# A change to a kernel

A Trainium2 kernel in Tile. Each change is traced through the code before it is run; then its result is given, and at the end why.

## The inputs

From the reference program:

~~~python
D_MODEL = 2048
BATCH = 1
SEQ = 256
DEPTH = 2
HEAD_DIM = 64
N_Q_HEADS = 16
N_KV_HEADS = 4
Q_PER_KV = N_Q_HEADS // N_KV_HEADS
ATTN_WIDTH = N_Q_HEADS * HEAD_DIM
KV_WIDTH = N_KV_HEADS * HEAD_DIM
WINDOW = 128
BLOCK = 128
ROPE_THETA = 10000.0
SGU_GROUPS = 8
SGU_GROUP_DIM = 128
SGU_WIDTH = SGU_GROUPS * SGU_GROUP_DIM
CHUNK = 128
N_BRANCHES = 2
D_FF = ((-(-8 * D_MODEL // 3) + 255) // 256) * 256
IN_WIDTH = ATTN_WIDTH + 2 * KV_WIDTH + 2 * SGU_WIDTH + N_BRANCHES * D_MODEL
EPS = 1e-6
kernel_name = "hybrid_gated_swa_sgu_block"
_drawn_inputs = setup_inputs
def setup_inputs(seed: int = 0) -> dict:
    key = jax.random.key(seed)
    ks = jax.random.split(key, 17)
    D = D_MODEL
    def nrm(k, shape, scale):
        return jax.random.normal(k, shape, jnp.float32) * scale
    return {
        "x": nrm(ks[0], (BATCH, SEQ, D), 1.0),
        "mix_norm": 1.0 + nrm(ks[1], (DEPTH, D), 0.02),
        "w_in": nrm(ks[2], (DEPTH, D, IN_WIDTH), D ** -0.5),
        "q_norm": 1.0 + nrm(ks[3], (DEPTH, HEAD_DIM), 0.02),
        "k_norm": 1.0 + nrm(ks[4], (DEPTH, HEAD_DIM), 0.02),
        "sinks": nrm(ks[5], (DEPTH, N_Q_HEADS), 0.5),
        "sgu_ln_g": 1.0 + nrm(ks[6], (DEPTH, SGU_WIDTH), 0.02),
        "sgu_ln_b": nrm(ks[7], (DEPTH, SGU_WIDTH), 0.02),
        "w_spatial": nrm(ks[8], (DEPTH, SGU_GROUPS, CHUNK, CHUNK), 0.5 * CHUNK ** -0.5),
        "b_spatial": 1.0 + nrm(ks[9], (DEPTH, SGU_GROUPS, CHUNK), 0.02),
        "w_attn_branch": nrm(ks[10], (DEPTH, ATTN_WIDTH, D), ATTN_WIDTH ** -0.5),
        "w_sgu_branch": nrm(ks[11], (DEPTH, SGU_WIDTH, D), SGU_WIDTH ** -0.5),
        "w_out": nrm(ks[12], (DEPTH, D, D), D ** -0.5),
        "ffn_norm": 1.0 + nrm(ks[13], (DEPTH, D), 0.02),
        "w_gate": nrm(ks[14], (DEPTH, D, D_FF), D ** -0.5),
        "w_up": nrm(ks[15], (DEPTH, D, D_FF), D ** -0.5),
        "w_down": nrm(ks[16], (DEPTH, D_FF, D), D_FF ** -0.5),
    }
def setup_inputs(seed=0):
    import zlib
    import numpy as np
    out = dict(_drawn_inputs(seed))
    spreads = {}
    factors = {'mix_norm': 4.044,
     'q_norm': 8.0,
     'k_norm': 8.0,
     'sinks': 197.044,
     'sgu_ln_g': 24.456,
     'sgu_ln_b': 24.146,
     'b_spatial': 5.525,
     'ffn_norm': 10.292}
    for name, (base, spread) in spreads.items():
        noise = np.random.default_rng([zlib.crc32(name.encode()), seed]).standard_normal(out[name].shape)
        drawn = base * np.exp(spread * noise) if base else spread * noise
        out[name] = __import__('jax').numpy.asarray(drawn.astype(out[name].dtype))
    for name, factor in factors.items():
        out[name] = (out[name] * factor).astype(out[name].dtype)
    return out
~~~

## The kernel

This version passes the check below. Parts that the changes do not touch are left out, as marked.

~~~python
from contextlib import ExitStack
import concourse.bass as bass
import concourse.tile as tile
from concourse import mybir
from concourse.masks import make_identity
from concourse._compat import with_exitstack
F32 = mybir.dt.float32
F32R = mybir.dt.float32r
AF = mybir.ActivationFunctionType
ALU = mybir.AluOpType
AX = mybir.AxisListType
P = 128
NT = 2
S = P * NT
D = 2048
DEPTH = 2
HD = 64
NQ = 16
NKV = 4
QW = NQ * HD
KVW = NKV * HD
G = 8
SW = G * P
FF = 5632
CW = 512
NCH = D // CW
EPS = 1e-6
B = 32
CW2 = 2 * CW
N_WARM = 8
N_RAW = 4
N_HIGH = 6
N_LOW = 5
N_BIG = 24
G_WAIT = 5
Q_FIRST = 15
Q_STEP = 4
LOAD_BY = (1, 1, 2, 3)
ROUNDS = ((0, 1, 2, 3), (4, 5, 6, 7), (8, 9, 10))
M_OUT, M_FFN, M_DOWN = 1, 1, 1
GELU_A = 0.044715
GELU_C = 0.7978845608028654
@with_exitstack
def hybrid_trunk(ctx: ExitStack, tc: tile.TileContext, x, mix_norm, w_in, q_norm, k_norm, sinks,
                 sgu_ln_g, sgu_ln_b, w_spatial, b_spatial, w_attn_branch, w_sgu_branch, w_out,
                 ffn_norm, w_gate, w_up, w_down, cosine, sine, out):
    nc = tc.nc
    const = ctx.enter_context(tc.tile_pool(name="const", bufs=1))
    lay = ctx.enter_context(tc.tile_pool(name="lay", bufs=1))
    big = ctx.enter_context(tc.tile_pool(name="big", bufs=N_BIG))
    wraw = ctx.enter_context(tc.tile_pool(name="wraw", bufs=N_RAW))
    wsum = ctx.enter_context(tc.tile_pool(name="wsum", bufs=1))
    whigh = ctx.enter_context(tc.tile_pool(name="whigh", bufs=N_HIGH))
    wlow = ctx.enter_context(tc.tile_pool(name="wlow", bufs=N_LOW))
    tmp = ctx.enter_context(tc.tile_pool(name="tmp", bufs=4))
    small = ctx.enter_context(tc.tile_pool(name="small", bufs=3))
    ps_acc = ctx.enter_context(tc.tile_pool(name="ps_acc", bufs=1, space=bass.MemoryType.PSUM))
    ps_at = ctx.enter_context(tc.tile_pool(name="ps_at", bufs=3, space=bass.MemoryType.PSUM))
# ... lines 59 to 62 left out
    def nm(s):
        uid[0] += 1
        return f"{s}_{uid[0]}"
    def slot(shape, dt=F32, name="s"):
        return big.tile(shape, dt, tag="s4", name=nm(name))
    def temp(shape=(P, CW), name="t"):
        return tmp.tile(list(shape), F32, tag="t2", name=nm(name))
    def tiny(n, name, bufs=None):
        return small.tile([P, n], F32, tag=f"{name}{n}", name=nm(name), bufs=bufs)
    O_KV, O_U, O_V, O_GATE = QW, QW + 2 * KVW, QW + 2 * KVW + SW, QW + 2 * KVW + 2 * SW
    NF = FF // CW
    PRODUCTS = ("11", "t1", "t2", "22", "t3", "21", "t4")
    class Job:
        def __init__(self, cols, units=None, m=0):
            self.cols = cols
            self.wide = cols[0].shape[1] == CW2
            self.pair = self.wide or len(cols) == 2
            self.units = units if units is not None else list(range(cols[0].shape[0] // CW))
            self.m = m
            self.steps = []
    jobs, loads, parts = [], [], []
    def load_of(job, u, h=None):
        ks = slice(u * CW, (u + 1) * CW) if h is None else slice(u * CW + h * 2 * P, u * CW + (h + 1) * 2 * P)
        loads.append((job, [c[ks, :].rearrange("(k p) n -> p k n", p=P) for c in job.cols]))
        return len(loads) - 1
    def add_job(cols, units=None, m=0):
        job = Job(cols, units, m)
        jobs.append(job)
        held = {}
        for u in job.units[:m]:
            held[u] = load_of(job, u, 0), load_of(job, u, 1)
        for i, name in enumerate(PRODUCTS if m else ()):
            for n, u in enumerate(job.units[:m]):
                a, b = held[u]
                v = {"11": (a, 0), "12": (a, 1), "21": (b, 0), "22": (b, 1), "new": (f"sum{len(jobs)}_{u}", 0)}
                dst, one, two = {"11": ("11", 0, 0), "22": ("22", 0, 0), "21": ("21", 0, 0),
                                 "t1": ("new", "12", "11"), "t2": ("11", "22", "new"),
                                 "t3": ("12", "22", "12"), "t4": ("new", "21", "11")}[name]
                parts.append((v[dst], one and (v[one], v[two]), b))
                job.steps.append((name, u, n == m - 1))
        for u in job.units[m:]:
            if not job.pair:
                a = load_of(job, u)
                for h in range(2):
                    parts.append(((a, h), None, a))
                    job.steps.append(("whole", u, (h, 0)))
            else:
                for h in range(2):
                    a = load_of(job, u, h)
                    for c in range(2):
                        parts.append(((a, c), None, a))
                        job.steps.append(("whole", u, (h, c)))
    for l in range(DEPTH):
        wl = w_in[l]
        for o in (0, None)[::-1 if l == 0 else 1]:
            add_job([wl[:, o:o + CW2] if o is not None else wl[:, O_KV:O_KV + CW]])
        for o in (O_V, O_U, O_GATE, O_GATE + CW2):
            add_job([wl[:, o:o + CW2]])
        for o in (0, CW2):
            add_job([w_attn_branch[l, :, o:o + CW2]])
        for o in (0, CW2):
            add_job([wl[:, O_GATE + D + o:O_GATE + D + o + CW2]])
            add_job([w_sgu_branch[l, :, o:o + CW2]])
        for o in (0, CW2):
            add_job([w_out[l, :, o:o + CW2]], m=M_OUT)
        for fs in ROUNDS:
            for f in fs[::2]:
                if f + 1 < NF:
                    for w in (w_gate, w_up):
                        add_job([w[l, :, f * CW:(f + 2) * CW]], m=M_FFN)
                else:
                    add_job([w[l, :, f * CW:(f + 1) * CW] for w in (w_gate, w_up)], m=M_FFN)
            for o in (0, CW2):
                add_job([w_down[l, :, o:o + CW2]], units=list(fs), m=M_DOWN)
    last_use = {}
    for i, (dst, total, newest) in enumerate(parts):
        for n in (dst[0], newest, *(w[0] for w in total or ())):
            last_use[n] = i
    class Stream:
        def __init__(self):
            self.raws, self.sums = [], {}
            self.highs, self.parts = [], []
            self.summed = 0
            self.at = 0
        def load(self):
            while len(self.raws) < len(loads):
                n = len(self.raws) - N_RAW
                if n >= 0 and last_use[n] >= len(self.parts):
                    return
                self.fetch()
        def fetch(self):
            job, srcs = loads[len(self.raws)]
            raw = wraw.tile([P, 2 * CW2], F32, tag="raw", name=nm("raw"))
# ... lines 156 to 172 left out
        def raw(self, at):
            n, j = at
            if isinstance(n, int):
                return self.raws[n][j]
            if n not in self.sums:
                self.sums[n] = wsum.tile([P, 2, CW], F32, tag="sum", name=nm("sum"))
            return self.sums[n]
        def pieces(self, i):
            return [slice(0, 1), slice(1, 2)] if i < 2 else [slice(0, 2)]
        def add(self):
            dst, total, _ = parts[self.summed]
            self.summed += 1
            if total:
                nc.vector.tensor_tensor(out=self.raw(dst), in0=self.raw(total[0]), in1=self.raw(total[1]),
                                        op=ALU.subtract)
        def high(self):
            i = len(self.highs)
            raw = self.raw(parts[i][0])
            hi = whigh.tile([P, 2, CW], F32R, tag="hi", name=nm("whi"))
            for k in self.pieces(i):
                nc.scalar.activation(hi[:, k, :], raw[:, k, :], AF.Copy)
            self.highs.append(hi)
        def low(self):
            i = len(self.parts)
            raw, hi = self.raw(parts[i][0]), self.highs[i]
            lo = wlow.tile([P, 2, CW], F32R, tag="lo", name=nm("wlo"))
            for k in self.pieces(i):
                nc.vector.tensor_tensor(out=lo[:, k, :], in0=raw[:, k, :], in1=hi[:, k, :].bitcast(F32),
                                        op=ALU.subtract)
            self.parts.append((hi, lo))
        def fill(self, upto):
            n = len(parts)
            while True:
                if len(self.highs) < min(upto + 1, n) and self.summed > len(self.highs):
                    self.high()
                elif len(self.parts) < min(upto, n) and len(self.highs) > len(self.parts):
                    self.low()
                elif self.summed < min(upto + 2, n):
                    self.add()
                else:
                    break
            self.load()
        def next(self):
            self.fill(self.at + min(N_LOW, 1 + self.at))
            self.at += 1
            return self.parts[self.at - 1]
    stream = Stream()
    steps = []
    slot_no = [0]
    coming = []
    def after(n, fn):
        steps.append((slot_no[0] + n, fn))
    def soon(fn):
        coming.append(fn)
    def flush():
        while coming:
            coming.pop(0)()
    def tick(n=1, first=None):
        slot_no[0] += n
        if first is not None:
            first()
        due = [s for s in steps if s[0] <= slot_no[0]]
        steps[:] = [s for s in steps if s[0] > slot_no[0]]
        for _, fn in sorted(due, key=lambda s: s[0]):
            fn()
    xs = const.tile([P, NT, D], F32, name="xs")
# ... lines 239 to 246 left out
    ident = const.tile([P, P], F32, name="ident")
# ... lines 248 to 250 left out
    table = const.tile([P, 1], F32, name="table")
    nc.scalar.activation(table, warm[:, :1], AF.Copy)
    pw_ = ps_at.tile([P, P], F32, tag="at", name="pwarm")
    for i in range(N_WARM):
        nc.tensor.matmul(pw_, warm, warm, start=True, stop=True)
    pf = ps_at.tile([P, CW], F32, tag="at", name="pf")
    nc.tensor.transpose(pf[:, :16], first_rows, ident[:16, :16])
    first_cols = const.tile([P, 16], F32, name="first_cols")
    nc.vector.tensor_copy(first_cols, pf[:, :16])
    neg_half = const.tile([P, 24], F32, name="neg_half")
    nc.gpsimd.memset(neg_half, -0.5)
    def bcast(dst, row):
        nc.gpsimd.dma_start(dst, row.unsqueeze(0).to_broadcast([P, row.shape[0]]))
    def rsqrt(dst, src, n):
        nc.gpsimd.tensor_tensor(out=dst, in0=src, in1=neg_half[:, :n], op=ALU.pow)
    banks = [0, 1, 2, 3, 4]
    job_no = [0]
    def acc(b):
        return ps_acc.tile([P, CW], F32, tag=f"acc{b}", name=nm("acc"))
    def three(ps, a, b, hi, lo, first, last):
        nc.tensor.matmul(ps, a, hi, start=first, stop=False, skip_group_check=True)
        nc.tensor.matmul(ps, a, lo, start=False, stop=False, skip_group_check=True)
        nc.tensor.matmul(ps, b, hi, start=False, stop=last, skip_group_check=True)
    def run(units, done):
        job = jobs[job_no[0]]
        job_no[0] += 1
        held = {}
        begun = set()
        n = 4 if job.pair else 2
        own = [acc(b) for b in banks[:n]]
        if job.m:
            a, e, x, y = own
            ps = [[x, y], [e, a]]
            banks[:] = [banks[4], banks[2], banks[3], banks[1], banks[0]]
            into = {"11": a, "t1": e, "t2": a, "22": e, "t3": a, "21": x, "t4": y}
            begun = {id(x), id(y)}
        else:
            ps = [own[2 * c:2 * c + 2] for c in range(n // 2)]
            banks[:] = banks[n:] + banks[:n]
        left = [sum(1 for s in job.steps if s[0] == "whole" and s[2][1] == c) for c in range(len(ps))]
        def kept(name, src):
            held[name] = temp(name=name)
            nc.scalar.activation(held[name], src, AF.Copy)
        for n, (name, u, at) in enumerate(job.steps):
            hi, lo = stream.next()
            flush()
            unit = units[u]
            if name != "whole":
                p = into[name]
                for k in range(2):
                    ah, al = unit.block(name, k)
                    three(p, ah, al, hi[:, k, :], lo[:, k, :], id(p) not in begun, at and k == 1)
                    begun.add(id(p))
                if at:
                    if name == "11":
                        nc.scalar.activation(x, a, AF.Copy)
                    elif name == "t1":
                        kept("p5", e)
                    elif name == "t2":
                        kept("u2", a)
                    elif name == "t3":
                        nc.scalar.activation(y, a, AF.Copy)
                    elif name == "t4":
                        nc.vector.tensor_tensor(out=e, in0=e, in1=held["u2"], op=ALU.add)
                        nc.vector.tensor_tensor(out=a, in0=a, in1=held["p5"], op=ALU.add)
                if n < len(job.steps) - 1:
                    tick(0.5)
                continue
            h, c = at
            left[c] -= 1
            for t in range(NT):
                p = ps[c][t]
                for kk in range(2):
                    k = 2 * h + kk
                    three(p, unit.hi[:, k, t * P:(t + 1) * P], unit.lo[:, k, t * P:(t + 1) * P], hi[:, kk, :], lo[:, kk, :],
                          id(p) not in begun, left[c] == 0 and kk == 1)
                    begun.add(id(p))
            tick(1, (lambda: done(c, ps[c])) if left[c] == 0 else None)
            if stream.at == len(parts):
                flush()
    class Unit:
        def __init__(self, sums):
            self.hi = slot([P, 4, S], F32R, "uh")
            self.lo = slot([P, 4, S], F32R, "ul")
            if sums:
                self.shi = slot([P, 4, 2, P], F32R, "sh")
                self.slo = slot([P, 4, 2, P], F32R, "sl")
        def block(self, name, k):
            if name in ("11", "21", "t4"):
                kk, t = {"11": (k, 0), "21": (2 + k, 0), "t4": (2 + k, 1)}[name]
                return tuple(w[:, kk, t * P:(t + 1) * P] for w in (self.hi, self.lo))
            i = {"t1": 0, "t2": 1, "t3": 2, "22": 3}[name]
            return self.shi[:, i, k, :], self.slo[:, i, k, :]
    def flat(v):
        return v.rearrange("p a b -> p (a b)") if len(v.shape) == 3 else v.rearrange("p a b c -> p (a b c)")
    def gathered(dst, src):
        blk = slot([P, 4, 4, NT, B], name="blk")
        for t in range(NT):
            nc.vector.transpose(blk[:, :, :, t, :].rearrange("p j k c -> p k j c"),
                                src[:, t, :].rearrange("p (k j c) -> p k j c", j=4, c=B))
        ov = dst.rearrange("p k (t i c) -> p i (k t) c", t=NT, c=B)
        for i in range(4):
            for j in range(4):
                nc.gpsimd.dma_start(ov[j * B:(j + 1) * B, i],
                                  blk[i * B:(i + 1) * B, j].rearrange("p k t c -> p (k t) c"))
    def transposed(units, c, src, scale=None, cols=None, on_pe=False, sums=False, at_once=False):
        unit = Unit(sums)
        def scaled(k):
            return (scale or 1.0) if cols is None else cols[:, k:k + 1]
        def highs(k0, n, src_t):
            step = n if cols is None else 1
            for k in range(0, n, step):
                nc.scalar.activation(unit.hi[:, k0 + k:k0 + k + step, :], src_t[:, k:k + step, :], AF.Copy,
                                     scale=scaled(k0 + k))
        def lows(k0, n, src_t):
            step = n if cols is None else 1
            for k in range(0, n, step):
                kk = slice(k0 + k, k0 + k + step)
                nc.vector.scalar_tensor_tensor(
                    out=flat(unit.lo[:, kk, :]), in0=flat(src_t[:, k:k + step, :]), scalar=scaled(k0 + k),
                    in1=flat(unit.hi[:, kk, :].bitcast(F32)), op0=ALU.mult, op1=ALU.subtract)
        def low(hi, lo, full):
            nc.vector.tensor_tensor(out=flat(lo), in0=flat(full), in1=flat(hi.bitcast(F32)), op=ALU.subtract)
        def ready():
            units[c] = unit
        def combined(f, n):
            s4 = slot([P, 4, 2, P], name="sums")
            a11, a12, a21, a22 = (f[:, 2 * h:2 * h + 2, t * P:(t + 1) * P] for t in range(2) for h in range(2))
            def first():
                for i, (p, q, op) in enumerate(((a21, a22, ALU.add), (s4[:, 0], a11, ALU.subtract),
                                                (a11, a21, ALU.subtract), (a12, s4[:, 1], ALU.subtract))):
                    nc.vector.tensor_tensor(out=s4[:, i], in0=p, in1=q, op=op)
                nc.scalar.activation(unit.hi, f, AF.Copy)
            def second():
                low(unit.hi, unit.lo, f)
                nc.scalar.activation(unit.shi, s4, AF.Copy)
            def third():
                low(unit.shi, unit.slo, s4)
                ready()
            for i, fn in enumerate((first, second, third)):
                after(n + i, fn)
        if on_pe:
            pts = []
            for b in range(2):
                pt = ps_at.tile([P, 2, S], F32, tag="at", name=nm("pt"))
                for kk in range(2):
                    k = 2 * b + kk
                    for t in range(NT):
                        nc.tensor.transpose(pt[:, kk, t * P:(t + 1) * P], src[:, t, k * P:(k + 1) * P], ident)
                highs(2 * b, 2, pt)
                pts.append(pt)
            def rest():
                for b in range(2):
                    lows(2 * b, 2, pts[b])
                ready()
            if at_once:
                rest()
            else:
                after(1, rest)
            return
        tt = slot([P, 4, S], name="tt")
        gathered(tt, src)
        if not sums:
            after(G_WAIT, lambda: highs(0, 4, tt))
            after(G_WAIT + 1, lambda: (lows(0, 2, tt[:, 0:2]), lows(2, 2, tt[:, 2:4]), ready()))
            return
        def scale_all():
            if cols is not None or scale is not None:
                for k in range(4) if cols is not None else (None,):
                    kk = slice(0, 4) if k is None else slice(k, k + 1)
                    nc.scalar.activation(tt[:, kk], tt[:, kk], AF.Copy, scale=scaled(k))
        after(G_WAIT, scale_all)
        combined(tt, G_WAIT + 1)
    class Norm:
        def __init__(self, cols):
            self.cols = cols
            self.ss = [tiny(NCH, f"ss{t}", 2) for t in range(NT)]
            self.units = [None] * NCH
        def squares(self, c):
            for t in range(NT):
                junk = temp(name="junk")
                nc.scalar.activation(junk, xs[:, t, c * CW:(c + 1) * CW], AF.Square,
                                     accum_out=self.ss[t][:, c:c + 1])
        def unit(self, c, on_pe=False, sums=False, at_once=False):
            transposed(self.units, c, xs[:, :, c * CW:(c + 1) * CW], cols=self.cols[:, 4 * c:4 * c + 4],
                       on_pe=on_pe, sums=sums, at_once=at_once)
        def finish(self):
            self.r, self.rh, self.rr = [], [], []
            for t in range(NT):
                v = tiny(1, f"var{t}", 2)
                nc.vector.tensor_reduce(out=v, in_=self.ss[t], axis=AX.X, op=ALU.add)
                nc.vector.tensor_scalar(out=v, in0=v, scalar1=1.0 / D, scalar2=EPS, op0=ALU.mult, op1=ALU.add)
                r_ = tiny(1, f"rstd{t}", 2)
                rsqrt(r_, v, 1)
                self.r.append(r_)
            def rest():
                for t in range(NT):
                    rh = tiny(1, f"rhalf{t}", 2)
                    nc.vector.tensor_scalar(out=rh, in0=self.r[t], scalar1=0.5, scalar2=None, op0=ALU.mult)
                    rr = tiny(1, f"rr{t}", 2)
                    nc.vector.tensor_tensor(out=rr, in0=self.r[t], in1=rh, op=ALU.mult)
                    self.rh.append(rh)
                    self.rr.append(rr)
            after(3, rest)
    norm = Norm(first_cols)
    norm.unit(0, True, at_once=True)
    after(1, lambda: norm.unit(1, True, at_once=True))
    after(3, lambda: norm.unit(2, True, at_once=True))
    after(5, lambda: norm.unit(3, True, at_once=True))
    for c in range(NCH):
        after(2 + c, lambda c=c: norm.squares(c))
    after(6, lambda: norm.finish())
    mask = const.tile([P, S], F32, name="mask")
    nc.gpsimd.memset(mask, 0.0)
    nc.gpsimd.affine_select(mask[:, :P], mask[:, :P], pattern=[[1, P]], base=0, channel_multiplier=-1,
                            compare_op=ALU.is_gt, fill=-1e30)
    nc.gpsimd.affine_select(mask[:, P:], mask[:, P:], pattern=[[-1, P]], base=0, channel_multiplier=1,
                            compare_op=ALU.is_ge, fill=-1e30)
    cs = const.tile([P, NT, HD // 2], F32, name="cs")
    sn = const.tile([P, NT, HD // 2], F32, name="sn")
    nc.gpsimd.dma_start(cs, cosine.rearrange("(t p) h -> p t h", p=P))
    nc.gpsimd.dma_start(sn, sine.rearrange("(t p) h -> p t h", p=P))
    NB = DEPTH * D // P
    NV = 2 * NB + DEPTH * G
    vrows = slot([NV, P], name="vrows")
    nc.gpsimd.dma_start(vrows[:NB, :], mix_norm.rearrange("l (k p) -> (l k) p", p=P))
    nc.gpsimd.dma_start(vrows[NB:2 * NB, :], ffn_norm.rearrange("l (k p) -> (l k) p", p=P))
    nc.gpsimd.dma_start(vrows[2 * NB:, :], b_spatial.rearrange("l g i -> (l g) i"))
    vcols = const.tile([P, NV], F32, name="vcols")
    def mix_cols(l):
        return vcols[:, l * 16:(l + 1) * 16]
    def ffn_cols(l):
        return vcols[:, NB + l * 16:NB + (l + 1) * 16]
    def columns():
        pv = ps_at.tile([P, CW], F32, tag="at", name="pv")
        nc.tensor.transpose(pv[:, :NV], vrows, ident[:NV, :NV])
        nc.vector.tensor_copy(vcols, pv[:, :NV])
    after(11, columns)
    H2 = HD // 2
    class Layer:
        def __init__(self, l):
            self.l = l
            self.wr = [None] * 2
            self.gn = lay.tile([P, 2, HD], F32, tag="gn", name=f"gn{l}")
            bcast(self.gn[:, 0, :], q_norm[l])
            bcast(self.gn[:, 1, :], k_norm[l])
            self.snk = lay.tile([P, NQ], F32, tag="snk", name=f"snk{l}")
            bcast(self.snk, sinks[l])
# ... lines 499 to 513 left out
        def tables(self):
            l, gn = self.l, self.gn
            self.nsnk = lay.tile([P, NQ], F32, tag="nsnk", name=f"nsnk{l}")
# ... lines 517 to 519 left out
            for i in range(2):
                ca = lay.tile([P, NT, 2, H2], F32, tag=f"ca{i}", name=f"ca{l}_{i}")
                sa = lay.tile([P, NT, 2, H2], F32, tag=f"sa{i}", name=f"sa{l}_{i}")
# ... lines 523 to 531 left out
        def spatial(self):
            self.wsT = slot([P, G, P], name="wsT")
            for b in range(2):
                pw = ps_at.tile([P, 4, P], F32, tag="at", name=nm("pw"))
                for g in range(4):
                    nc.tensor.transpose(pw[:, g, :], self.wr[b][:, g, :], ident)
                nc.vector.tensor_copy(self.wsT[:, 4 * b:4 * b + 4, :], pw)
    layer = [None] * DEPTH
    def prepare(l):
        layer[l] = pl = Layer(l)
        after(6, pl.tables)
    def parameters(pl):
        for n, i in ((13, 2), (17, 3), (21, 0), (25, 1)):
            after(n, lambda i=i: pl.fetch(i, nc.sync))
        after(34, pl.spatial)
    class Attention:
        def __init__(self, pl):
            self.pl = pl
            self.qT = [None] * 2
            self.att = [None] * 2
            self.attT = [None] * 2
            self.live = {}
        def rotate(self, src, n, rope, outs, late, then):
            ca, sa = rope
            v3 = src.rearrange("p t (n d) -> p t n d", d=HD)
            sq = slot([P, NT, n, HD], name="sq")
            rq = tiny(NT * n, "rq")
            def squares():
                nc.scalar.activation(sq.rearrange("p t n d -> p t (n d)"), src, AF.Square)
            def norms():
                ssq = tiny(NT * n, "ssq")
                nc.vector.tensor_reduce(out=ssq, in_=sq.rearrange("p t n d -> p (t n) d"), axis=AX.X, op=ALU.add)
                nc.vector.tensor_scalar(out=ssq, in0=ssq, scalar1=1.0 / HD, scalar2=EPS, op0=ALU.mult, op1=ALU.add)
                rsqrt(rq, ssq, NT * n)
            def scaled():
                nc.vector.tensor_tensor(
                    out=v3, in0=v3, op=ALU.mult,
                    in1=rq.rearrange("p (t n) -> p t n", n=n).unsqueeze(3).to_broadcast([P, NT, n, HD]))
            def swapped():
                for hf in range(2):
                    nc.vector.tensor_tensor(
                        out=sq[:, :, :, hf * H2:(hf + 1) * H2], in0=v3[:, :, :, (1 - hf) * H2:(2 - hf) * H2],
                        in1=sa[:, :, hf, :].unsqueeze(2).to_broadcast([P, NT, n, H2]), op=ALU.mult)
            def straight():
                nc.vector.tensor_tensor(
                    out=v3, in0=v3, op=ALU.mult,
                    in1=ca.rearrange("p t a h -> p t (a h)").unsqueeze(2).to_broadcast([P, NT, n, HD]))
            def joined():
                for o in (outs or [v3]):
                    nc.vector.tensor_tensor(out=o, in0=v3, in1=sq, op=ALU.add)
            for i, step in enumerate((squares, norms, None, None, scaled, swapped, straight, joined)):
                if step is not None:
                    after(1 + i + late, step)
            after(9 + late, then)
        def keys(self, kv):
            self.kv = kv
            kd = slot([P, NT, NKV, 2, HD], name="kd")
            self.kT = slot([P, NKV, S], name="kT")
            self.rotate(kv[:, :, :KVW], NKV, self.pl.rope[1], [kd[:, :, :, j, :] for j in range(2)], 0,
                        lambda: gathered(self.kT, kd.rearrange("p t n a d -> p t (n a d)")))
        def queries(self, c, q):
            self.qT[c] = slot([P, 4, S], name="qT")
            self.att[c] = slot([P, NT, CW], name="att")
            self.rotate(q, NQ // 2, self.pl.rope[0], None, 3 * c, lambda: gathered(self.qT[c], q))
        def begin(self):
            n = Q_FIRST
            for c in range(2):
                for t in range(NT):
                    for g in (2 * c, 2 * c + 1):
                        after(n, lambda t=t, g=g: self.scores(t, g))
                        n += Q_STEP
                after(n + 7, lambda c=c: transposed(self.attT, c, self.att[c]))
        def scores(self, t, g):
            nk = P * (t + 1)
            mk = mask[:, P:] if t == 0 else mask
            snk, nsnk = self.pl.snk, self.pl.nsnk
            pr = slot([P, 2, 2, S], name="pr")
            pr4 = pr.rearrange("p i j k -> p (i j) k")
            nm_, es, den, rd = (tiny(4, w) for w in ("negm", "es", "den", "rd"))
            pss = []
            for j in range(2):
                pscore = ps_at.tile([P, 2, S], F32, tag="at", name=nm("psc"))
                for i in range(2):
                    pair = 2 * g + i
                    nc.tensor.matmul(pscore[:, i, :nk],
                                     self.qT[pair // 4][j * HD:(j + 1) * HD, pair % 4, t * P:(t + 1) * P],
                                     self.kT[j * HD:(j + 1) * HD, g, :nk], start=True, stop=True)
                pss.append(pscore)
            def masked():
                for j in range(2):
                    nc.vector.tensor_tensor(out=pr[:, :, j, :nk], in0=pss[j][:, :, :nk],
                                            in1=mk.unsqueeze(1).to_broadcast([P, 2, nk]), op=ALU.add)
                mx = tiny(4, "mx")
                nc.vector.tensor_reduce(out=mx, in_=pr4[:, :, :nk], axis=AX.X, op=ALU.max)
                nc.vector.scalar_tensor_tensor(out=nm_, in0=mx, scalar=-1.0, in1=nsnk[:, 4 * g:4 * g + 4],
                                               op0=ALU.mult, op1=ALU.min)
                nc.vector.tensor_tensor(out=es, in0=nm_, in1=snk[:, 4 * g:4 * g + 4], op=ALU.add)
            def exps():
                nc.scalar.activation(es, es, AF.Exp)
                for h in range(4):
                    nc.scalar.activation(pr4[:, h, :nk], pr4[:, h, :nk], AF.Exp, bias=nm_[:, h:h + 1],
                                         accum_out=den[:, h:h + 1])
            def inverse():
                nc.vector.tensor_tensor(out=den, in0=den, in1=es, op=ALU.add)
                nc.vector.reciprocal(out=rd, in_=den)
            pT = []
            def weights():
                for kb in range(t + 1):
                    pt = ps_at.tile([P, 4, P], F32, tag="at", name=nm("ppt"))
                    for h in range(4):
                        nc.tensor.transpose(pt[:, h, :], pr4[:, h, kb * P:(kb + 1) * P], ident)
                    pT_ = temp((P, 4, P), "pT")
                    nc.scalar.activation(pT_, pt, AF.Copy)
                    pT.append(pT_)
            po = [None]
            def values():
                po[0] = p = ps_at.tile([P, 4, HD], F32, tag="at", name=nm("po"))
                for h in range(4):
                    for kb in range(t + 1):
                        nc.tensor.matmul(p[:, h, :], pT[kb][:, h, :],
                                         self.kv[:, kb, KVW + g * HD:KVW + (g + 1) * HD],
                                         start=kb == 0, stop=kb == t)
            def weighted():
                o = (g % 2) * 256
                nc.vector.tensor_tensor(out=self.att[g // 2][:, t, o:o + 256].rearrange("p (h d) -> p h d", d=HD),
                                        in0=po[0], in1=rd.unsqueeze(2).to_broadcast([P, 4, HD]), op=ALU.mult)
            for n, step in ((1, masked), (2, exps), (4, inverse), (6, weights), (9, values), (10, weighted)):
                after(n, step)
    class Spatial:
        def __init__(self, pl, nrm):
            self.pl, self.nrm = pl, nrm
            self.vt, self.sguT = [None] * 2, [None] * 2
        def gelu(self, ps, dst):
            sq = slot([P, NT, CW], name="sq")
            for t in range(NT):
                nc.scalar.activation(sq[:, t, :], ps[t], AF.Square, scale=self.nrm.r[t])
            def halved():
                for t in range(NT):
                    nc.vector.tensor_scalar(out=dst[:, t, :], in0=ps[t], scalar1=self.nrm.rh[t], scalar2=None,
                                            op0=ALU.mult)
            def inner():
                nc.vector.scalar_tensor_tensor(out=flat(sq), in0=flat(sq), scalar=1.0 / GELU_A, in1=flat(dst),
                                               op0=ALU.add, op1=ALU.mult)
            def tanh():
                nc.scalar.activation(sq, sq, AF.Tanh, scale=2.0 * GELU_C * GELU_A)
            def outer():
                nc.vector.scalar_tensor_tensor(out=flat(dst), in0=flat(sq), scalar=1.0, in1=flat(dst),
                                               op0=ALU.add, op1=ALU.mult)
            soon(halved)
            for i, fn in enumerate((inner, tanh, outer)):
                after(1 + i, fn)
        def v(self, c, ps):
            self.vt[c] = vt = slot([P, NT, CW], name="v")
            self.gelu(ps, vt)
            for t in range(NT):
                after(4 + 3 * t + 6 * c, lambda t=t: self.center(c, t))
        def center(self, c, t):
            vt = self.vt[c]
# ... lines 690 to 695 left out
            ve = tiny(4, "ve")
            nc.vector.tensor_scalar(out=ve, in0=mv2[:, :, 1], scalar1=EPS, scalar2=None, op0=ALU.add)
            rv = tiny(4, "rv")
            rsqrt(rv, ve, 4)
            def normed():
                for g in range(4):
                    nc.vector.tensor_scalar(out=vt[:, t, g * P:(g + 1) * P], in0=vt[:, t, g * P:(g + 1) * P],
                                            scalar1=mv[:, 2 * g:2 * g + 1], scalar2=rv[:, g:g + 1],
                                            op0=ALU.subtract, op1=ALU.mult)
                sl = slice(c * CW, (c + 1) * CW)
                nc.vector.tensor_tensor(out=vt[:, t, :], in0=vt[:, t, :], in1=self.pl.lng[:, sl], op=ALU.mult)
                nc.vector.tensor_tensor(out=vt[:, t, :], in0=vt[:, t, :], in1=self.pl.lnb[:, sl], op=ALU.add)
            after(2, normed)
        def u(self, c, ps):
            ut = slot([P, NT, CW], name="u")
            self.gelu(ps, ut)
            for b in range(2):
                after(12 + 3 * b + 6 * c, lambda b=b: self.mix(c, b, ut))
            after(19 + 6 * c, lambda: transposed(self.sguT, c, ut))
        def mix(self, c, b, ut):
            pg = ps_at.tile([P, 2, NT, P], F32, tag="at", name=nm("psg"))
            for i in range(2):
                g = 4 * c + 2 * b + i
                o = (2 * b + i) * P
                nc.tensor.matmul(pg[:, i], self.pl.wsT[:, g, :], self.vt[c][:, :, o:o + P], start=True, stop=True)
            def gated():
                for i in range(2):
                    g = 4 * c + 2 * b + i
                    o = (2 * b + i) * P
                    u = ut[:, :, o:o + P]
                    bc = 2 * NB + G * self.pl.l + g
                    nc.vector.scalar_tensor_tensor(out=u, in0=pg[:, i], scalar=vcols[:, bc:bc + 1], in1=u,
                                                   op0=ALU.add, op1=ALU.mult)
            after(1, gated)
    def residual(units, nxt, sums, out_at=None):
        for j in range(0, NCH, 2):
            def done(c, ps, j=j):
                o = j + c
                soon(lambda: added(o, ps))
                if nxt is not None:
                    after(1, lambda: nxt.unit(o, on_pe=o == 2, sums=sums and o == 0))
                    after(2, lambda: nxt.squares(o))
                    if o == NCH - 1:
                        after(4, lambda: nxt.finish())
            def added(o, ps):
                for t in range(NT):
                    n = 2 if out_at is not None and o == NCH - 1 else 1
                    w = CW // n
                    for i in range(n):
                        sl = slice(o * CW + i * w, o * CW + (i + 1) * w)
                        nc.vector.tensor_tensor(out=xs[:, t, sl], in0=ps[t][:, i * w:(i + 1) * w], in1=xs[:, t, sl],
                                                op=ALU.add)
                        if out_at is not None:
                            eng = nc.sync if i == 0 else nc.scalar
                            eng.dma_start(out_at[0, t * P:(t + 1) * P, sl], xs[:, t, sl])
            run(units, done)
    prepare(0)
    for l in range(DEPTH):
        pl = layer[l]
        parameters(pl)
        kv = slot([P, NT, CW], name="kv")
        qs = [slot([P, NT, CW], name="q") for _ in range(2)]
        att, spa = Attention(pl), Spatial(pl, norm)
        def scaled_into(dst, ps):
            for t in range(NT):
                nc.vector.tensor_scalar(out=dst[:, t, :], in0=ps[t], scalar1=norm.r[t], scalar2=None, op0=ALU.mult)
        def kv_done(c, ps):
            soon(lambda: scaled_into(kv, ps))
            att.keys(kv)
            if l:
                att.begin()
        def q_done(c, ps):
            soon(lambda: scaled_into(qs[c], ps))
            att.queries(c, qs[c])
            if c == 1 and not l:
                att.begin()
        for done in (kv_done, q_done)[::-1 if l else 1]:
            run(norm.units, done)
        run(norm.units, spa.v)
        run(norm.units, spa.u)
        ga, gb, mT = [None] * NCH, [None] * NCH, [None] * NCH
        def gate(dst, j):
            def done(c, ps):
                dst[j + c] = slot([P, NT, CW], name="gate")
                for t in range(NT):
                    nc.scalar.activation(dst[j + c][:, t, :], ps[t], AF.Tanh, scale=norm.rh[t])
            run(norm.units, done)
        def branch(dst, j, units, then=None):
            def done(c, ps):
                d = dst[j + c]
                def gated():
                    for t in range(NT):
                        nc.vector.scalar_tensor_tensor(out=d[:, t, :], in0=d[:, t, :], scalar=1.0, in1=ps[t],
                                                       op0=ALU.add, op1=ALU.mult)
                        if then is not None:
                            then(j + c, t)
                soon(gated)
                if then is not None:
                    after(1, lambda: transposed(mT, j + c, ga[j + c], scale=0.5, on_pe=j + c == 2,
                                                sums=M_OUT and j + c == 0))
            run(units, done)
        def merge(j, t):
            nc.vector.tensor_tensor(out=ga[j][:, t, :], in0=ga[j][:, t, :], in1=gb[j][:, t, :], op=ALU.add)
        for j in (0, 2):
            gate(ga, j)
        for j in (0, 2):
            branch(ga, j, att.attT)
        for j in (0, 2):
            gate(gb, j)
            branch(gb, j, spa.sguT, merge)
        norm = Norm(ffn_cols(l))
        residual(mT, norm, M_FFN)
        nxt = Norm(mix_cols(l + 1)) if l + 1 < DEPTH else None
        for i, fs in enumerate(ROUNDS):
            hid, hT = {}, {}
            def gate_done(f, ps):
                hid[f] = a = slot([P, NT, CW], name="hid")
                for t in range(NT):
                    nc.scalar.activation(a[:, t, :], ps[t], AF.Tanh, scale=norm.rh[t])
                def gated():
                    for t in range(NT):
                        th = a[:, t, :]
                        nc.vector.scalar_tensor_tensor(out=th, in0=th, scalar=1.0, in1=ps[t], op0=ALU.add, op1=ALU.mult)
                soon(gated)
            def up_done(f, ps):
                a = hid[f]
                def upped():
                    for t in range(NT):
                        nc.vector.scalar_tensor_tensor(out=a[:, t, :], in0=ps[t], scalar=norm.rr[t], in1=a[:, t, :],
                                                       op0=ALU.mult, op1=ALU.mult)
                soon(upped)
                after(1, lambda: transposed(hT, f, a, on_pe=f == fs[2], sums=f in fs[:M_DOWN]))
            for f in fs[::2]:
                if f + 1 < NF:
                    run(norm.units, lambda c, ps: gate_done(f + c, ps))
                    run(norm.units, lambda c, ps: up_done(f + c, ps))
                else:
                    run(norm.units, lambda c, ps: (gate_done, up_done)[c](f, ps))
            if i == len(ROUNDS) - 1:
                if nxt is not None:
                    prepare(l + 1)
                residual(hT, nxt, False, out if nxt is None else None)
            else:
                residual(hT, None, False)
        norm = nxt
_INS = ['x', 'mix_norm', 'w_in', 'q_norm', 'k_norm', 'sinks', 'sgu_ln_g', 'sgu_ln_b', 'w_spatial', 'b_spatial',
        'w_attn_branch', 'w_sgu_branch', 'w_out', 'ffn_norm', 'w_gate', 'w_up', 'w_down']
_OUTS = [((1, S, D), 'float32')]
def kernel(**inputs):
    import numpy as _np
    import concourse.bacc as _bacc
    import concourse.tile as _tile
    from concourse import mybir as _mybir
    from concourse.bass_utils import run_bass_kernel_spmd as _run
    nc = _bacc.Bacc("TRN2", target_bir_lowering=False, num_devices=1)
    arrays, args = {}, []
    def give(name, a):
        arrays[f"in_{name}_dram"] = a
        args.append(nc.dram_tensor(f"in_{name}_dram", a.shape, _mybir.dt.from_np(a.dtype), kind="ExternalInput").ap())
# ... lines 855 to 861 left out
    for i, (shape, dtype) in enumerate(_OUTS):
        dt = _mybir.dt.from_np(_np.dtype(dtype))
        args.append(nc.dram_tensor(f"out_{i}_dram", shape, dt, kind="ExternalOutput").ap())
# ... lines 865 to 869 left out
~~~

## The check

Each version is built for the chip and then run in the instruction-level simulator with its race detector on. The run must end, and the outputs must be finite and agree with the reference within bounds. A version can fail by a data race, a semaphore race, a deadlock, NaN or inf, wrong values, a read of memory that it has not written, or a refusal by the build. The simulator fills memory that was never written with NaN and refuses most reads of bytes that still belong to an earlier tile. Tile gives a tile its slot at its first write; tiles of one tag take their slots in the order in which the code first writes them, while other ready work may be reordered; a deadlock over slots is found when the kernel is built.

## Change 1, to the kernel above

~~~diff
--- before.py
+++ after.py
@@ -32,12 +32,13 @@
 N_HIGH = 6
 N_LOW = 5
 N_BIG = 24
-G_WAIT = 5
+G_BUSY, G_LAND = 3.5, 1.5
 Q_FIRST = 15
 Q_STEP = 4
-LOAD_BY = (1, 1, 2, 3)
+LOAD_BY = (1, 2, 3, 4)
 ROUNDS = ((0, 1, 2, 3), (4, 5, 6, 7), (8, 9, 10))
 M_OUT, M_FFN, M_DOWN = 1, 1, 1
+M_GATE, M_ATT, M_SGU = (0, 1, 1, 1), (1, 0), (1, 0)
 GELU_A = 0.044715
 GELU_C = 0.7978845608028654
 @with_exitstack
@@ -116,13 +117,13 @@
         wl = w_in[l]
         for o in (0, None)[::-1 if l == 0 else 1]:
             add_job([wl[:, o:o + CW2] if o is not None else wl[:, O_KV:O_KV + CW]])
-        for o in (O_V, O_U, O_GATE, O_GATE + CW2):
-            add_job([wl[:, o:o + CW2]])
-        for o in (0, CW2):
-            add_job([w_attn_branch[l, :, o:o + CW2]])
-        for o in (0, CW2):
-            add_job([wl[:, O_GATE + D + o:O_GATE + D + o + CW2]])
-            add_job([w_sgu_branch[l, :, o:o + CW2]])
+        for o, m in ((O_V, 0), (O_U, 0), (O_GATE, M_GATE[0]), (O_GATE + CW2, M_GATE[1])):
+            add_job([wl[:, o:o + CW2]], m=m)
+        for i, o in enumerate((0, CW2)):
+            add_job([w_attn_branch[l, :, o:o + CW2]], m=M_ATT[i])
+        for i, o in enumerate((0, CW2)):
+            add_job([wl[:, O_GATE + D + o:O_GATE + D + o + CW2]], m=M_GATE[2 + i])
+            add_job([w_sgu_branch[l, :, o:o + CW2]], m=M_SGU[i])
         for o in (0, CW2):
             add_job([w_out[l, :, o:o + CW2]], m=M_OUT)
         for fs in ROUNDS:
@@ -333,8 +334,10 @@
             self.hi = slot([P, 4, S], F32R, "uh")
             self.lo = slot([P, 4, S], F32R, "ul")
             if sums:
-                self.shi = slot([P, 4, 2, P], F32R, "sh")
-                self.slo = slot([P, 4, 2, P], F32R, "sl")
+                self.more()
+        def more(self):
+            self.shi = slot([P, 4, 2, P], F32R, "sh")
+            self.slo = slot([P, 4, 2, P], F32R, "sl")
         def block(self, name, k):
             if name in ("11", "21", "t4"):
                 kk, t = {"11": (k, 0), "21": (2 + k, 0), "t4": (2 + k, 1)}[name]
@@ -343,6 +346,7 @@
             return self.shi[:, i, k, :], self.slo[:, i, k, :]
     def flat(v):
         return v.rearrange("p a b -> p (a b)") if len(v.shape) == 3 else v.rearrange("p a b c -> p (a b c)")
+    gather_end = [0]
     def gathered(dst, src):
         blk = slot([P, 4, 4, NT, B], name="blk")
         for t in range(NT):
@@ -353,6 +357,29 @@
             for j in range(4):
                 nc.gpsimd.dma_start(ov[j * B:(j + 1) * B, i],
                                   blk[i * B:(i + 1) * B, j].rearrange("p k t c -> p (k t) c"))
+        gather_end[0] = max(gather_end[0], slot_no[0]) + G_BUSY
+        return gather_end[0] + G_LAND - slot_no[0]
+    def combine(unit, f, n, then=None):
+        s4 = slot([P, 4, 2, P], name="sums")
+        a11, a12, a21, a22 = (f[:, 2 * h:2 * h + 2, t * P:(t + 1) * P] for t in range(2) for h in range(2))
+        def low(hi, lo, full):
+            nc.vector.tensor_tensor(out=flat(lo), in0=flat(full), in1=flat(hi.bitcast(F32)), op=ALU.subtract)
+        def first():
+            for i, (p, q, op) in enumerate(((a21, a22, ALU.add), (s4[:, 0], a11, ALU.subtract),
+                                            (a11, a21, ALU.subtract), (a12, s4[:, 1], ALU.subtract))):
+                nc.vector.tensor_tensor(out=s4[:, i], in0=p, in1=q, op=op)
+            if then is not None:
+                nc.scalar.activation(unit.hi, f, AF.Copy)
+        def second():
+            if then is not None:
+                low(unit.hi, unit.lo, f)
+            nc.scalar.activation(unit.shi, s4, AF.Copy)
+        def third():
+            low(unit.shi, unit.slo, s4)
+            if then is not None:
+                then()
+        for i, fn in enumerate((first, second, third)):
+            after(n + i, fn)
     def transposed(units, c, src, scale=None, cols=None, on_pe=False, sums=False, at_once=False):
         unit = Unit(sums)
         def scaled(k):
@@ -369,26 +396,8 @@
                 nc.vector.scalar_tensor_tensor(
                     out=flat(unit.lo[:, kk, :]), in0=flat(src_t[:, k:k + step, :]), scalar=scaled(k0 + k),
                     in1=flat(unit.hi[:, kk, :].bitcast(F32)), op0=ALU.mult, op1=ALU.subtract)
-        def low(hi, lo, full):
-            nc.vector.tensor_tensor(out=flat(lo), in0=flat(full), in1=flat(hi.bitcast(F32)), op=ALU.subtract)
         def ready():
             units[c] = unit
-        def combined(f, n):
-            s4 = slot([P, 4, 2, P], name="sums")
-            a11, a12, a21, a22 = (f[:, 2 * h:2 * h + 2, t * P:(t + 1) * P] for t in range(2) for h in range(2))
-            def first():
-                for i, (p, q, op) in enumerate(((a21, a22, ALU.add), (s4[:, 0], a11, ALU.subtract),
-                                                (a11, a21, ALU.subtract), (a12, s4[:, 1], ALU.subtract))):
-                    nc.vector.tensor_tensor(out=s4[:, i], in0=p, in1=q, op=op)
-                nc.scalar.activation(unit.hi, f, AF.Copy)
-            def second():
-                low(unit.hi, unit.lo, f)
-                nc.scalar.activation(unit.shi, s4, AF.Copy)
-            def third():
-                low(unit.shi, unit.slo, s4)
-                ready()
-            for i, fn in enumerate((first, second, third)):
-                after(n + i, fn)
         if on_pe:
             pts = []
             for b in range(2):
@@ -409,23 +418,29 @@
                 after(1, rest)
             return
         tt = slot([P, 4, S], name="tt")
-        gathered(tt, src)
+        n = gathered(tt, src)
         if not sums:
-            after(G_WAIT, lambda: highs(0, 4, tt))
-            after(G_WAIT + 1, lambda: (lows(0, 2, tt[:, 0:2]), lows(2, 2, tt[:, 2:4]), ready()))
+            after(n, lambda: highs(0, 4, tt))
+            after(n + 1, lambda: (lows(0, 2, tt[:, 0:2]), lows(2, 2, tt[:, 2:4]), ready()))
             return
         def scale_all():
             if cols is not None or scale is not None:
                 for k in range(4) if cols is not None else (None,):
                     kk = slice(0, 4) if k is None else slice(k, k + 1)
                     nc.scalar.activation(tt[:, kk], tt[:, kk], AF.Copy, scale=scaled(k))
-        after(G_WAIT, scale_all)
-        combined(tt, G_WAIT + 1)
+        after(n, scale_all)
+        combine(unit, tt, n + 1, ready)
     class Norm:
         def __init__(self, cols):
             self.cols = cols
             self.ss = [tiny(NCH, f"ss{t}", 2) for t in range(NT)]
             self.units = [None] * NCH
+        def add_sums(self, c):
+            f = slot([P, 4, S], name="full")
+            unit = self.units[c]
+            nc.vector.tensor_tensor(out=flat(f), in0=flat(unit.hi.bitcast(F32)), in1=flat(unit.lo.bitcast(F32)), op=ALU.add)
+            unit.more()
+            combine(unit, f, 1)
         def squares(self, c):
             for t in range(NT):
                 junk = temp(name="junk")
@@ -460,6 +475,7 @@
     for c in range(NCH):
         after(2 + c, lambda c=c: norm.squares(c))
     after(6, lambda: norm.finish())
+    after(30, lambda: norm.add_sums(0))
     mask = const.tile([P, S], F32, name="mask")
     nc.gpsimd.memset(mask, 0.0)
     nc.gpsimd.affine_select(mask[:, :P], mask[:, :P], pattern=[[1, P]], base=0, channel_multiplier=-1,
@@ -600,7 +616,7 @@
                     for g in (2 * c, 2 * c + 1):
                         after(n, lambda t=t, g=g: self.scores(t, g))
                         n += Q_STEP
-                after(n + 7, lambda c=c: transposed(self.attT, c, self.att[c]))
+                after(n + 7, lambda c=c: transposed(self.attT, c, self.att[c], sums=c == 0 and sum(M_ATT)))
         def scores(self, t, g):
             nk = P * (t + 1)
             mk = mask[:, P:] if t == 0 else mask
@@ -711,7 +727,7 @@
             self.gelu(ps, ut)
             for b in range(2):
                 after(12 + 3 * b + 6 * c, lambda b=b: self.mix(c, b, ut))
-            after(19 + 6 * c, lambda: transposed(self.sguT, c, ut))
+            after(19 + 6 * c, lambda: transposed(self.sguT, c, ut, sums=c == 0 and sum(M_SGU)))
         def mix(self, c, b, ut):
             pg = ps_at.tile([P, 2, NT, P], F32, tag="at", name=nm("psg"))
             for i in range(2):
@@ -733,7 +749,7 @@
                 o = j + c
                 soon(lambda: added(o, ps))
                 if nxt is not None:
-                    after(1, lambda: nxt.unit(o, on_pe=o == 2, sums=sums and o == 0))
+                    after(2 if o == 2 else 1, lambda: nxt.unit(o, on_pe=o == 2, sums=sums and o == 0))
                     after(2, lambda: nxt.squares(o))
                     if o == NCH - 1:
                         after(4, lambda: nxt.finish())
@@ -791,7 +807,8 @@
                             then(j + c, t)
                 soon(gated)
                 if then is not None:
-                    after(1, lambda: transposed(mT, j + c, ga[j + c], scale=0.5, on_pe=j + c == 2,
+                    after(2 if j + c == 2 else 1,
+                          lambda: transposed(mT, j + c, ga[j + c], scale=0.5, on_pe=j + c == 2,
                                                 sums=M_OUT and j + c == 0))
             run(units, done)
         def merge(j, t):
@@ -824,7 +841,7 @@
                         nc.vector.scalar_tensor_tensor(out=a[:, t, :], in0=ps[t], scalar=norm.rr[t], in1=a[:, t, :],
                                                        op0=ALU.mult, op1=ALU.mult)
                 soon(upped)
-                after(1, lambda: transposed(hT, f, a, on_pe=f == fs[2], sums=f in fs[:M_DOWN]))
+                after(2 if f == fs[2] else 1, lambda: transposed(hT, f, a, on_pe=f == fs[2], sums=f in fs[:M_DOWN]))
             for f in fs[::2]:
                 if f + 1 < NF:
                     run(norm.units, lambda c, ps: gate_done(f + c, ps))
@@ -834,7 +851,7 @@
             if i == len(ROUNDS) - 1:
                 if nxt is not None:
                     prepare(l + 1)
-                residual(hT, nxt, False, out if nxt is None else None)
+                residual(hT, nxt, sum(M_GATE), out if nxt is None else None)
             else:
                 residual(hT, None, False)
         norm = nxt
~~~

### Trace

1. Hunks in order.
- Constants: `G_WAIT` gives way to `G_BUSY, G_LAND`. `LOAD_BY` changes, and its use is in left-out lines. `M_GATE, M_ATT, M_SGU` are added.
- Job list: three of the four gate jobs, the first attention branch and the first SGU branch get `m=1` (raw, sum, hi, lo and acc tags, and `t2` for the kept copies).
- `Unit.more` writes nothing; it makes `shi`, `slo` (tag `s4`).
- `gathered` returns a delay from `gather_end`. `combine` is lifted out of `transposed`.
- `add_sums` adds `full`, `sums`, `sh`, `sl`, all 4 KiB `s4` tiles, at slot 30.
- `attT[0]`, `sguT[0]` and layer 1's `norm.units[0]` get sums. The on-PE unit 2 moves one tick later.

2. Names. `combine` uses `slot`, `flat` and `after`, all in scope. `gathered` changes `gather_end[0]`, a list. `sums=c == 0 and sum(M_ATT)` gives 1 or False, and `Unit` only tests truth. In the last residual `nxt` is None, so `sum(M_GATE)` is unused. No pool grows: `big` stays at 24 slots of 4 KiB.

3. Are the sums written before an `m` job reads them? Layer 0 ticks: kv 8, q to 24, V to 40, U to 56, first gate to 72. The second gate is the first with `m=1`, so it reads `shi` from 72. `add_sums(0)` runs at 30, `combine` steps at 31, 32, 33. With `then=None` it leaves `hi` and `lo` alone and writes only `s4`, `shi`, `slo`. `full` is hi+lo, the scaled value, so the operands match what `scale_all` would give. All operands are SBUF on VectorE or ScalarE starting at partition 0, so the Trainium skill's two-quadrant hang does not arise. Closed.

4. Are branch units ready when `run` fetches `units[u]`? `begin` is at 24: scores at 39, 43, 47, 51, then 55, 59, 63, 67. `transposed` for att 0 is at 62: `gather_end` 65.5, n=5, `combine` 68 to 70. The second gate ticks 72.5 to 75.5 by halves, then 76.5 to 87.5. SGU 0 is gathered at 74 and combined by 82.5. Att 1 runs at 78.5: end 82, n=5, ready at 84.5. SGU 1 runs at 81.5: end 85.5, n=5.5, highs due 87, ready due 88. The attention branch starts at 87.5 and needs unit 1 at 91; the SGU branch is far later. Closed.

5. Delayed unit 2. After a residual ending at T, unit 2 transposes near T+1 and is ready about T+2. The next `m` job needs unit 2 at T+7.5, and layer 1's q job at T+8. Unit 3 gathers at T+1, ready about T+7, needed at T+11.5 or T+12. In round 3, f=10 transposes at T+2 and is needed at T+7.5. These close.

6. PSUM seeding. In an `m` job ScalarE copies `a` into `x`, `y`, and later matmuls use `start=False`. The Trainium skill says ScalarE does not set the written bits, and a matmul adds where an earlier matmul left them set. Banks before the second gate: after the first gate `banks` is [3,4,0,1,2], so a,e,x,y = 3,4,0,1. Banks 0 and 1 were filled across 512 columns by the first gate. The attention branch gets [2,0,1,4,3], so a,e,x,y = 2,0,1,4, also fully written before. The accumulation opens over old set bits and adds to the seed, as intended. Each bank holds one tile, with no second group to clear its bits.

7. Weight stream. An attention job has two loads for the product unit and two half loads for unit 1. `load` stops on `last_use[n] >= len(self.parts)`, with indices made from the same `parts` list, so a raw tile is not refilled while a product needs it. The sum tag has one buffer: `t1` and `t2` use it, then `t4`, in order. How `LOAD_BY` acts is in left-out lines.

8. Do the 24 `s4` slots suffice? At tick 56: norm 8+2, kv, kT, qT1, att0, two pr, wsT, two v, two u, two sq = 23. At 69: norm 10, kv, two pr, wsT, two v, two u, tt, att1, `sums`, hi, lo = 23, kT being free after the scores at 67. At 70, with one pr, no tt, and `shi`, `slo` added, the total is at most 23. At 84.5, before the old tt goes: norm 10, att0 4, att1 2, ga 2, SGU0 4, two tt = 24.

9. At 86.5 `ga2` is written: norm 10, att units 6, SGU0 4, SGU1's tt 1, ga0 to ga2 3 = 24. At 87.5 `done` writes `ga3`, which would be the 25th. Then SGU1's hi and lo follow. In code order nothing has been freed. Does this lock?

10. The attention branch must free a slot without `ga3`. `ga3` reads e=4 and a=3 of the second gate. The attention job's a, e, x are banks 2, 0, 1, freed by the first gate and by `ga2`; only y=4 waits for `ga3`. `PRODUCTS` runs 11, t1, t2, 22, t3 before anything needs y: the seed `activation(y, a, ...)` comes after t3, and t4 later. `block` reads `shi`, `slo` only in t1, t2, t3, 22. So these matmuls can go ahead of the blocked activation, as other ready work, and free two slots.

11. That leaves 22. `ga3` makes 23, SGU1's hi 24, and SGU1's lo must wait. The attention unit's own hi and lo are used again by the second attention branch (`for j in (0, 2)`), so t4 does not free them. That branch takes banks 3, 1, 4, 0. They need only `ga3`'s read, whose slot is counted above, and the in-place `gated` updates, which need no new `s4` tile. After its unit 0 matmuls, attention unit 0's hi and lo are free and SGU1's lo is written, long before the SGU branch. There is no cycle, provided ready work passes the blocked `ga3` write.

12. Later peaks. First gb pair: norm 10, ga 4, SGU 6, gb 2 = 22. Second pair: by `gb2` and `gb3` only unit 3 of the norm is left, so norm 2, ga 2, SGU 4, mT0 4, mT1 2, gb 2 = 16, the merged ga0 and ga1 being released by their gathers. Layer 1 follows the same ticks through its gates, since the q and kv pair ends at 24 there too, so step 9 recurs with the same way out.

13. Values. The seven-product form is algebraically the one used on `w_out`; only the rounding changes, on a quarter of a gate's units or half of a branch's. The bounds are not printed, so a small risk stays.

14. Weighing. The first write over capacity is `ga3` at 25 of 24 slots. The order of `PRODUCTS` and bank y being the sole shared bank close it, by reordering. The residual risk is a build-time deadlock, then precision. The riskiest new access, `shi` of `norm.units[0]`, is closed by `after(30, lambda: norm.add_sums(0))` against a first read after 72. The forecast is a pass.

Verdict before the run: it passes the check (chance of passing: 70 in 100).

### Result

The version deadlocked.

~~~text
DeadlockException: Deadlock detected!
Tile gate_484_2609 (needed by I-2610, InstActivation from kernel.py::797) is waiting for a slot of tag 's4' of pool 'big' (bufs=24); all of that tag's slots are held by gate_403_2161, gate_406_2184, gate_481_2590, sh_162_927, sh_350_1887, sh_430_2267, sl_163_928, sl_351_1888, sl_431_2268, tt_467_2478, uh_22_211, uh_348_1885, uh_38_280, uh_428_2265, uh_453_2395, uh_56_352, uh_9_143, ul_10_144, ul_23_212, ul_349_1886, ul_39_281, ul_429_2266, ul_454_2396, ul_57_353.
Tile raw_497_2649 (needed by I-2650, InstDMACopy from kernel.py::169) is waiting for a slot of tag 'raw' of pool 'wraw' (bufs=4); all of that tag's slots are held by raw_459_2423, raw_464_2462, raw_474_2523, raw_496_2647.
If the tiles on a line above must be live at the same time, raise bufs= for their tag or give some of them another tag.
  line 882, in kernel: with _tile.TileContext(nc, schedule_with_timeline_sim=True) as tc, tc.manual_schedule(engines={_mybir.EngineType.PE}):
~~~

## Trying a fix

Steps 9 to 11 count `ga3` as the 25th tile, then close it by assuming that work passes its write. In the message `gate_484` is that write. The 24 holders are ten norm tiles, six attention tiles, four of SGU unit 0, SGU unit 1's `tt_467`, and three gates. The attention job's ScalarE work, such as `activation(x, a, ...)`, comes later in the code. `t2` overwrites `a` after that seed, so `sh_350` and `sl_351` stay held if ScalarE does not pass the gate. The `raw_497` line fits this. The SGU `sums=c == 0 and sum(M_SGU)` sets it off: `sh_430` and `sl_431` are made long before use. A repair can make them after the attention branches, and delay SGU unit 1's `hi` and `lo` past `t3`. Every product job then stays.

~~~diff
--- before.py
+++ after.py
@@ -33,5 +33,5 @@
 N_LOW = 5
 N_BIG = 24
-G_BUSY, G_LAND = 3.5, 1.5
+G_BUSY, G_LAND, G_LATE = 3.5, 1.5, 4
 Q_FIRST = 15
 Q_STEP = 4
@@ -381,5 +381,11 @@
         for i, fn in enumerate((first, second, third)):
             after(n + i, fn)
-    def transposed(units, c, src, scale=None, cols=None, on_pe=False, sums=False, at_once=False):
+    def add_sums(units, c):
+        f = slot([P, 4, S], name="full")
+        unit = units[c]
+        nc.vector.tensor_tensor(out=flat(f), in0=flat(unit.hi.bitcast(F32)), in1=flat(unit.lo.bitcast(F32)), op=ALU.add)
+        unit.more()
+        combine(unit, f, 1)
+    def transposed(units, c, src, scale=None, cols=None, on_pe=False, sums=False, at_once=False, late=0):
         unit = Unit(sums)
         def scaled(k):
@@ -419,5 +425,5 @@
             return
         tt = slot([P, 4, S], name="tt")
-        n = gathered(tt, src)
+        n = gathered(tt, src) + late
         if not sums:
             after(n, lambda: highs(0, 4, tt))
@@ -436,10 +442,4 @@
             self.ss = [tiny(NCH, f"ss{t}", 2) for t in range(NT)]
             self.units = [None] * NCH
-        def add_sums(self, c):
-            f = slot([P, 4, S], name="full")
-            unit = self.units[c]
-            nc.vector.tensor_tensor(out=flat(f), in0=flat(unit.hi.bitcast(F32)), in1=flat(unit.lo.bitcast(F32)), op=ALU.add)
-            unit.more()
-            combine(unit, f, 1)
         def squares(self, c):
             for t in range(NT):
@@ -476,5 +476,5 @@
         after(2 + c, lambda c=c: norm.squares(c))
     after(6, lambda: norm.finish())
-    after(30, lambda: norm.add_sums(0))
+    after(30, lambda: add_sums(norm.units, 0))
     mask = const.tile([P, S], F32, name="mask")
     nc.gpsimd.memset(mask, 0.0)
@@ -728,5 +728,5 @@
             for b in range(2):
                 after(12 + 3 * b + 6 * c, lambda b=b: self.mix(c, b, ut))
-            after(19 + 6 * c, lambda: transposed(self.sguT, c, ut, sums=c == 0 and sum(M_SGU)))
+            after(19 + 6 * c, lambda: transposed(self.sguT, c, ut, late=G_LATE * c))
         def mix(self, c, b, ut):
             pg = ps_at.tile([P, 2, NT, P], F32, tag="at", name=nm("psg"))
@@ -818,4 +818,6 @@
         for j in (0, 2):
             branch(ga, j, att.attT)
+        if sum(M_SGU):
+            after(1, lambda: add_sums(spa.sguT, 0))
         for j in (0, 2):
             gate(gb, j)
~~~

At `ga3` the count is norm 10, attention 6, SGU0 2, `tt` 1, gates 4: 23. SGU1's `hi` and `lo` come near tick 91, after `t3` at 90 frees two, so the peak is still 23. SGU0's sums run from 104 to 107 with the attention tiles gone, at most 22, before the SGU branch at 118.5. At the second `gb` pair only unit 3 of the norm is left when the gates are written, and the count is 16. Layer 1's count and the rounding remain the risks, so a pass is likely but not certain. Chance of passing: 77 in 100.

The patched version passed the check.

The pass confirms that making SGU unit 0's sums after the attention branches, with SGU unit 1's split delayed, clears the deadlock; it was not run on a chip. It does not show which of the two hunks was needed, nor the counts of 22, 23 and 16. "`t2` overwrites `a`" is wrong: `t2` adds into `a`. The patch cures the fault and keeps every product job; it gives up the earlier preparation of SGU unit 0's sums and of SGU unit 1's `hi` and `lo`.

## Why change 1 failed

The deciding rule comes from the code and the message: slots are fixed, tiles of one tag are first written in code order, and a blocked write is safe only if what frees a slot need not follow it. Before the change none of the norm, attention and SGU units live at that write carried sums, and SGU unit 1's `hi` and `lo` were already made: 8 + 4 + 2 + 2 + 4 made `ga[3]` the twentieth tile, so its write never had to wait for the attention branch.

On a chip. The build stops while the instructions are being ordered, so no program exists and nothing reaches a chip.

The trace in hindsight. Step 9 counted the 25th tile exactly. Steps 10 and 11 went wrong: "these matmuls can go ahead of the blocked activation, as other ready work". They checked banks and, of the ScalarE work, named only the seed of `y`. The way out also needs the seed `nc.scalar.activation(x, a, AF.Copy)`, `kept("p5", e)` and `kept("u2", a)`: each reads a bank that `t2`, `22` or `t3` then adds into, and each comes after the write of `ga[3]` in the code.

That later ScalarE work passes a blocked ScalarE write was assumed, not shown. "May be reordered" permits an escape without promising one.

Step 12's claim that layer 1 has "the same way out" falls with it, and step 14 rested the pass on it. Step 13's rounding concern was not tested on the failing version, which was never simulated; the patched version keeps the same product jobs and is within the bounds.

To carry over. When a change adds long-lived tiles to a full tag, and a write in code order, on an engine that issues its instructions in the order written, needs one slot more than `bufs`, count it as a likely deadlock unless the work that frees a slot, with all that it waits for, comes before the blocked write in the code or needs nothing later on that write's engine. Trace seeds, copies and operand splits as well as matmuls.
